# A change to a kernel

A Trainium2 kernel in raw Bass. Each change is traced through the code before it is run; then its result is given, and at the end why.

## The inputs

From the reference program:

~~~python
D_MODEL = 2048
BATCH = 1
SEQ = 512
DEPTH = 1
DEC_BATCH = 8
DEC_SEQ = 4
PAST_LEN = 4096
PAGE_SIZE = 128
D_RNN = D_MODEL // 2
RNN_HEADS = 8
RNN_HEAD_DIM = D_RNN // RNN_HEADS
RNN_CONV_W = 4
LRU_C = 8.0
D_CONV = D_MODEL // 2
CONV_W = 31
N_KEYS = 128
N_EXPERTS = N_KEYS * N_KEYS
PEER_HEADS = 8
PEER_TOPK = 16
D_KEY = 256
D_HALF = D_KEY // 2
PEER_BLOCK = 128
EPS = 1e-6
IN_COLS = 2 * D_RNN + 2 * D_CONV + 2 * D_MODEL
kernel_name = 'hawk_conformer_peer_hybrid_step'
_drawn_inputs = setup_inputs
def setup_inputs(seed: int = 0) -> dict:
    key = jax.random.key(seed)
    ks = jax.random.split(key, 32)
    nrm = jax.random.normal
    f32 = jnp.float32
    u_lam = jax.random.uniform(ks[10], (DEPTH, D_RNN), f32, 0.9, 0.999)
    sig_lam = u_lam ** (1.0 / LRU_C)
    lam = jnp.log(sig_lam) - jnp.log1p(-sig_lam)
    return {
        'x_prompt': nrm(ks[0], (BATCH, SEQ, D_MODEL), f32),
        'x_sample': nrm(ks[1], (DEC_BATCH, DEC_SEQ, D_MODEL), f32),
        'state_rnn_conv': nrm(ks[2], (DEPTH, DEC_BATCH, RNN_CONV_W - 1, D_RNN), f32),
        'state_rnn_h': 0.5 * nrm(ks[3], (DEPTH, DEC_BATCH, D_RNN), f32),
        'state_cm_conv': 0.5 * nrm(ks[4], (DEPTH, DEC_BATCH, CONV_W - 1, D_CONV), f32),
        'g_mix': 1.0 + 0.02 * nrm(ks[5], (DEPTH, D_MODEL), f32),
        'w_in': nrm(ks[6], (DEPTH, D_MODEL, IN_COLS), f32) * D_MODEL ** -0.5,
        'w_rconv': nrm(ks[7], (DEPTH, RNN_CONV_W, D_RNN), f32) * RNN_CONV_W ** -0.5,
        'b_rconv': 0.01 * nrm(ks[8], (DEPTH, D_RNN), f32),
        'w_r': nrm(ks[9], (DEPTH, RNN_HEADS, RNN_HEAD_DIM, RNN_HEAD_DIM), f32) * RNN_HEAD_DIM ** -0.5,
        'b_r': 0.01 * nrm(ks[11], (DEPTH, D_RNN), f32),
        'w_i': nrm(ks[12], (DEPTH, RNN_HEADS, RNN_HEAD_DIM, RNN_HEAD_DIM), f32) * RNN_HEAD_DIM ** -0.5,
        'b_i': 0.01 * nrm(ks[13], (DEPTH, D_RNN), f32),
        'lam': lam,
        'w_a': nrm(ks[14], (DEPTH, D_RNN, D_MODEL), f32) * D_RNN ** -0.5,
        'w_cconv': nrm(ks[15], (DEPTH, CONV_W, D_CONV), f32) * CONV_W ** -0.5,
        'b_cconv': 0.01 * nrm(ks[16], (DEPTH, D_CONV), f32),
        'ln_g': 1.0 + 0.02 * nrm(ks[17], (DEPTH, D_CONV), f32),
        'ln_b': 0.01 * nrm(ks[18], (DEPTH, D_CONV), f32),
        'w_b': nrm(ks[19], (DEPTH, D_CONV, D_MODEL), f32) * D_CONV ** -0.5,
        'w_out': nrm(ks[20], (DEPTH, D_MODEL, D_MODEL), f32) * D_MODEL ** -0.5,
        'g_ffn': 1.0 + 0.02 * nrm(ks[21], (DEPTH, D_MODEL), f32),
        'w_q': nrm(ks[22], (DEPTH, D_MODEL, PEER_HEADS * D_KEY), f32) * D_MODEL ** -0.5,
        'keys1': nrm(ks[23], (DEPTH, PEER_HEADS, N_KEYS, D_HALF), f32) * D_HALF ** -0.5,
        'keys2': nrm(ks[24], (DEPTH, PEER_HEADS, N_KEYS, D_HALF), f32) * D_HALF ** -0.5,
        'u_tab': nrm(ks[25], (DEPTH, N_EXPERTS, D_MODEL), f32) * D_MODEL ** -0.5,
        'v_tab': 0.25 * nrm(ks[26], (DEPTH, N_EXPERTS, D_MODEL), f32),
        'g_final': 1.0 + 0.02 * nrm(ks[27], (D_MODEL,), f32),
    }
def setup_inputs(seed=0):
    import zlib
    import numpy as np
    out = dict(_drawn_inputs(seed))
    spreads = {}
    factors = {'b_r': 21.518,
     'b_i': 8.0,
     'b_cconv': 4.781,
     'ln_g': 4.267,
     'ln_b': 7.125,
     'g_ffn': 3.164,
     'g_final': 7.938}
    for name, (base, spread) in spreads.items():
        noise = np.random.default_rng([zlib.crc32(name.encode()), seed]).standard_normal(out[name].shape)
        drawn = base * np.exp(spread * noise) if base else spread * noise
        out[name] = __import__('jax').numpy.asarray(drawn.astype(out[name].dtype))
    for name, factor in factors.items():
        out[name] = (out[name] * factor).astype(out[name].dtype)
    return out
~~~

## The kernel

This version passes the check below. Parts that the changes do not touch are left out, as marked.

~~~python
import concourse.bass as bass
from concourse import mybir
from contextlib import ExitStack
F32 = mybir.dt.float32
F32R = mybir.dt.float32r
I32 = mybir.dt.int32
U32 = mybir.dt.uint32
ALU = mybir.AluOpType
ACT = mybir.ActivationFunctionType
AX = mybir.AxisListType
P = 128
D = 2048
DC = D // P
CH = 1024
CC = CH // P
TP = 512
NB, NS = 8, 4
TS = NB * NS
T = TP + TS
TH = T // 2
TX = TP + P
NT = TX // P
RW, CW = 4, 31
RPAD = RW - 1 + NS
CPAD = CW - 1 + NS
RFLAT = RW - 1 + TP + NB * RPAD
CFLAT = CW - 1 + TP + NB * CPAD
SCAN = TP + NB * (NS + 1)
# ... lines 29 to 37 left out
NA, NBT = P + TS, 3 * P
COLS = (slice(NBT, T), slice(0, NBT))
WIDTH = (NA, NBT)
TILES = (slice(0, 2), slice(2, 5))
# ... lines 42 to 54 left out
PER_CHUNK = 20 + CW + 4
# ... lines 56 to 58 left out
PIECE = KP * P
R_WR, R_BR, R_BRG, R_BIG, R_LAM = 0, 4, 5, 6, 7
R_WC, R_BC, R_LNG, R_LNB, R_GM = 8, 39, 40, 41, 42
R_SRC, R_SH, R_N = 44, 68, 76
# ... lines 63 to 70 left out
class Steps:
    def __init__(self, eng, sem):
        self.eng, self.sem, self.base, self.n = eng, sem, 0, 0
    def mark(self, ins):
        ins.then_inc(self.sem, 1)
        self.n += 1
    def link(self, ins, alone=False):
        self.mark(ins)
# ... lines 79 to 81 left out
    def before(self, back):
        self.eng.wait_ge(self.sem, self.base + self.n + 1 - back)
# ... lines 84 to 91 left out
def hybrid_step(nc, x_prompt, x_sample, state_rnn_conv, state_rnn_h, state_cm_conv, g_mix, w_in,
# ... lines 93 to 106 left out
    with ExitStack() as ctx:
# ... lines 108 to 113 left out
        def region(at, n, dt=F32):
            regions.append(nc.alloc_sbuf_tensor_at(f"region{len(regions)}", [P, n], dt, offset=ARENA_AT + 4 * at))
            return regions[-1][:, :]
        o_w = 2 * DC * T
        o_2 = o_w + 8 * PIECE
        o_3 = o_2 + NT * D
# ... lines 120 to 123 left out
        xh = region(0, DC * T, F32R).rearrange("p (k t) -> p k t", t=T)
        xl = region(DC * T, DC * T, F32R).rearrange("p (k t) -> p k t", t=T)
        xh_f, xl_f = xh.bitcast(F32), xl.bitcast(F32)
        wlo_t = region(o_w, 4 * PIECE, F32R)
        whi_t = region(o_w + 4 * PIECE, 4 * PIECE, F32R)
        wlo = [wlo_t[:, s * PIECE:(s + 1) * PIECE] for s in range(4)]
        whi = [whi_t[:, s * PIECE:(s + 1) * PIECE] for s in range(4)]
        wraw = [region(o_w + s * PIECE, PIECE) for s in range(4)]
        wide = [wraw[s].rearrange("p (k n) -> p k n", n=2 * P) for s in range(4)]
        whi_f = [whi[s].bitcast(F32) for s in range(4)]
        junk = region(0, D)
        xp = region(DC * T, DC * T).rearrange("p (k t) -> p k t", t=T)
        reg_d = region(o_2, NT * D)
        reg_c = region(o_3, NT * D)
        xt = reg_c.rearrange("p (t d) -> p t d", d=D)
        o_h = o_2 + 9896
        reg_h = region(o_h, 2 * CC * T + CC * E_N)
        ha = reg_h[:, 0:CC * T].rearrange("p (c t) -> p c t", t=T)
        dc = reg_h[:, CC * T:2 * CC * T].rearrange("p (c t) -> p c t", t=T)
        ex = reg_h[:, 2 * CC * T:2 * CC * T + CC * E_N].rearrange("p (c e) -> p c e", e=E_N)
        o_u = o_h + CC * T
        o_b = o_2 + 3072
        xa = region(0, 2 * D).rearrange("p (t d) -> p t d", d=D)
        xna = region(2 * D, 2 * D).rearrange("p (t d) -> p t d", d=D)
# ... lines 148 to 154 stand in the diff
        xnb = region(o_b, 3 * D).rearrange("p (t d) -> p t d", d=D)
        junk_n = [region(3 * D, D), region(o_h, D)]
        u_a = [region(at, D) for at in (o_w + 4 * PIECE, o_w + 6 * PIECE, o_u)]
        v_a = [region(at, D) for at in (o_u + D, o_u + 2 * D)]
        u_b = [region(at, D) for at in (o_w + 4 * PIECE, o_w + 6 * PIECE, o_u, 2 * D)]
        v_b = [region(at, D) for at in (o_u + D, o_u + 2 * D, 3 * D, o_2)]
        xfb = [region(at, D) for at in (o_w, o_w + 2 * PIECE, o_h)]
        xf = [xa[:, 0, :], xa[:, 1, :], xfb[0], xfb[1], xfb[2]]
        gffn = [region(o_u + 2 * D, D), region(o_2, D)]
        gfin = region(o_h + D, D)
        assert o_h + 2 * D <= o_u and o_u + 3 * D <= o_k and o_b + 3 * D <= o_h
        def xn_tile(u):
            return xna[:, u >> 3, :] if u < UNITS_A else xnb[:, (u - UNITS_A) >> 3, :]
        def xnt(g, k):
            return xnta[:, k, :] if g == 0 else xntb[k // CC][:, k % CC, :]
        def scores(u):
# ... lines 171 to 173 left out
            return xp[:, 2 * h:2 * h + 2, t * P:(t + 1) * P]
        reg_k = region(o_k, 2048)
        reg_f = region(o_f, 2 * TX)
        reg_g = region(o_g, 1216)
        keysT = reg_k.rearrange("p (s h k) -> p s h k", s=2, h=HEADS)
        diag = reg_k.rearrange("p (k m) -> p k m", m=P)
        rows = reg_d[:, 0:CH]
        cmrows = reg_d[:, CH:3 * CH].rearrange("p (a n) -> p a n", a=2)
        krows = reg_d[:, 3 * CH:5 * CH].rearrange("p (s h d) -> p s h d", s=2, h=HEADS)
        at = [0]
        def cut(n):
            at[0] += n
            return reg_d[:, at[0] - n:at[0]]
        yg, ig = cut(T), cut(T)
        xcv, bb, hh, acc31, sums = cut(576), cut(SCAN), cut(SCAN), cut(TP), cut(TS)
        rg, th, t1, t2, cg = (cut(T) for _ in range(5))
        assert 3072 <= at[0] - 5 * T and at[0] == 6032
        xrpad, glupad, aa = cut(576), cut(816), cut(SCAN)
        cmT = cut(CC * NB * (CW - 1)).rearrange("p (c e) -> p c e", c=CC)
        assert at[0] <= o_h - o_2
        spare_gate = region(o_b + 3 * D, NBT)
        assert o_b + 3 * D + NBT <= o_h
        sg = [(reg_f[:, 0:NBT], reg_f[:, NBT:2 * NBT]), (reg_f[:, 2 * NBT:3 * NBT], spare_gate)]
        blockT = [reg_f[:, j * NBT:(j + 1) * NBT] for j in range(2)]
        atm = [0]
        reg_m = region(o_m, ARENA - o_m)
# ... lines 200 to 209 left out
        par = par_t.rearrange("p (c r) -> p c r", r=R_N)
# ... lines 211 to 252 left out
        xp_ready, xb_again = sem("xp_ready"), sem("xb_again")
# ... lines 254 to 260 left out
        cg_ready, glu_ready, dc_ready = sem("cg_ready"), sem("glu_ready"), sem("dc_ready")
# ... lines 262 to 301 left out
        def _(sp):
            for t in range(NT - 1):
                sp.dma_start(xt[:, t, :], x_prompt[0, t * P:(t + 1) * P, :]).then_inc(x_in[t], 16)
            for g in range(4):
                sp.dma_start(xt[g * TS:(g + 1) * TS, NT - 1, :], xs_rows).then_inc(x_in[NT - 1], 16)
            for r, src in [(R_WR, w_rconv[0]), (R_BR, b_rconv), (R_BRG, b_r), (R_BIG, b_i), (R_LAM, lam),
                           (R_WC, w_cconv[0]), (R_BC, b_cconv), (R_LNG, ln_g), (R_LNB, ln_b),
                           (R_GM, g_mix.rearrange("l (a n) -> (l a) n", n=CH)),
                           (R_SRC, state_rnn_conv.rearrange("l b j n -> (l b j) n")), (R_SH, state_rnn_h[0])]:
                sp.dma_start(rows[r:r + src.shape[0], :], src).then_inc(rows_in, 16)
            def piece(s, w, half, col, free):
                sp.wait_ge(*free)
                part(sp)
                cols = bass.ds(col, P) if not isinstance(col, int) else slice(col, col + P)
# ... lines 316 to 330 left out
            def columns(w, col, ks, frees, s0=0):
                for n, free in enumerate(frees):
                    sp.wait_ge(*free)
                    part(sp)
                    cols = bass.ds(col, 2 * P) if not isinstance(col, int) else slice(col, col + 2 * P)
# ... lines 336 to 366 left out
            def rows_of_b():
                sp.wait_ge(gb_done, 2 * DC + 1)
                for t in range(3):
                    sp.dma_start(xp[:, :, t * P:(t + 1) * P],
# ... lines 371 to 390 left out
            for n, (dst, t) in enumerate(((y_prompt[0, 3 * P:4 * P, :], 0), (xs_out, 1), (y_prompt[0, 0:P, :], 2),
                                          (y_prompt[0, P:2 * P, :], 3), (y_prompt[0, 2 * P:3 * P, :], 4))):
                sp.wait_ge(y_ready, n + 1)
                sp.dma_start(dst, xf[t][0:TS, :] if t == 1 else xf[t]).then_inc(out_p, 16)
            sp.wait_ge(out_p, 16 * NT)
        @block.gpsimd
        def _(pool):
            step = Steps(pool, pool_step)
            step.link(nc.gpsimd.memset(ones, 1.0))
            step.link(nc.gpsimd.memset(small[:, 64:65], EPS))
            step.link(nc.gpsimd.memset(mask, 0.0))
            step.link(nc.gpsimd.memset(sel_t, 0.0))
            step.link(nc.gpsimd.affine_select(out=ident, in_=ident, compare_op=ALU.not_equal, fill=1.0,
                                              base=0, pattern=[[-1, P]], channel_multiplier=1))
            for g in range(4):
                q = slice(g * TS, (g + 1) * TS)
                step.link(nc.gpsimd.memset(mask[q, g:g + 1], 1.0))
                step.link(nc.gpsimd.tensor_copy(sel[q, 1, 0:TS], ident[q, q]))
            step.link(nc.gpsimd.iota(iota_s, pattern=[[1, TOPK]], base=0, channel_multiplier=0,
                                     allow_small_or_imprecise_dtypes=True))
            step.link(nc.gpsimd.memset(xrpad[:, 0:RW - 1], 0.0))
            step.link(nc.gpsimd.memset(glupad[:, 0:CW - 1], 0.0))
            nc.gpsimd.memset(aa, 0.0).then_inc(const_ready, 1)
            cm = state_cm_conv.rearrange("l (a b) j n -> a (l b j) n", a=2)
            for a in range(2):
                pool.dma_start(cmrows[0:NB * (CW - 1) // 2, a, :], cm[a]).then_inc(cm_in, 16)
            pool.dma_start(krows[:, 0], keys1.rearrange("l h k d -> k (l h) d")).then_inc(keys_in, 16)
            pool.dma_start(krows[:, 1], keys2.rearrange("l h k d -> k (l h) d")).then_inc(keys_in, 16)
            def gather(rows_ap, slot, landed, idx, k):
                part(pool)
                pool.indirect_dma_start(out=slot, out_offset=None, in_=rows_ap,
                                        in_offset=bass.IndirectOffsetOnAxis(ap=idx[:, k:k + 1], axis=0)
# ... lines 423 to 429 left out
            pool.wait_ge(xp_ready, 5)
            pool.dma_start(xa[:, 0, :], x_prompt[0, NBT:TP, :]).then_inc(x_again, 16)
            for g in range(4):
                pool.dma_start(xa[g * TS:(g + 1) * TS, 1, :], xs_rows).then_inc(x_again, 16)
# ... lines 434 to 474 left out
        def _(act):
# ... lines 476 to 484 left out
            def root(n, tiles=slice(0, NT)):
# ... lines 486 to 493 left out
            for b in range(2):
                last = nc.scalar.activation(par[:, 4 * b:4 * b + 4, :],
# ... lines 496 to 499 left out
            for k in range(DC):
                act.wait_ge(xT_done, k + 1)
                nc.scalar.activation(xh[:, k, :], ps[:, k % 4, 0:T], ACT.Copy,
                                     scale=par[:, k % CC, R_GM + k // CC:R_GM + k // CC + 1]).then_inc(xT_act, 1)
# ... lines 504 to 520 left out
            aa_s = aa[:, TP:SCAN].rearrange("p (b j) -> p b j", j=NS + 1)
            def one(ap, c):
                return ap[:, c:c + 1] if isinstance(c, int) else ap[:, bass.ds(c, 1)]
            def channel_chunk(c, more):
# ... lines 525 to 529 left out
                nc.scalar.activation(xr_s[:, :, RW - 1:RPAD],
                                     halves[0][:, 1, TP - TH:TH].rearrange("p (b s) -> p b s", s=NS), ACT.Copy)
                nc.scalar.activation(xr_s[:, :, 0:RW - 1],
                                     par[:, c, R_SRC:R_SH].rearrange("p (b j) -> p b j", j=RW - 1),
# ... lines 534 to 540 left out
                nc.scalar.activation(rg, ps[:, 0, 0:T], ACT.Sigmoid, bias=par[:, c, R_BRG:R_BRG + 1]).then_inc(rg_ready, 1)
                act.wait_ge(igate_done, c + 2)
                nc.scalar.activation(ig, ps[:, 1, 0:T], ACT.Sigmoid, bias=par[:, c, R_BIG:R_BIG + 1]).then_inc(ig_ready, 1)
# ... lines 544 to 547 left out
                nc.scalar.activation(aa_s[:, :, 1:NS + 1], rg[:, TP:T].rearrange("p (b s) -> p b s", s=NS),
# ... lines 549 to 568 left out
            def norm_squares(g):
                for c in range(CC):
# ... lines 571 to 573 left out
                    nc.scalar.activation(sqb[c % 2][:, COLS[g]], dc[:, c, COLS[g]], ACT.Square).then_inc(sq_ready, 1)
            def norm_root(g):
                act.wait_ge(sq_used, g * CC + CC)
                nc.scalar.activation(rg[:, COLS[g]], bank(3)[:, 0:WIDTH[g]], ACT.Sqrt, bias=eps,
                                     scale=1.0 / CH).then_inc(sd_ready, 1)
            def norm_silu(g):
                for c in range(CC):
                    act.wait_ge(scaled, g * CC + c + 1)
                    nc.scalar.activation(silu[g][:, c, :], dc[:, c, COLS[g]], ACT.Silu, scale=par[:, c, R_LNG:R_LNG + 1],
                                         bias=par[:, c, R_LNB:R_LNB + 1]).then_inc(silu_ready, 1)
# ... lines 584 to 593 left out
            act.dma_start(cc_s[0, :, 0:CW - 1 - NS, :], state_cm_conv[0, :, NS:CW - 1, :]).then_inc(out_a, 16)
# ... lines 595 to 600 left out
            for b in range(NB):
                act.dma_start(cc_s[0, b, CW - 1 - NS:CW - 1, :],
                              rows_out[E_CCS + b * NS:E_CCS + (b + 1) * NS, :]).then_inc(out_a, 16)
# ... lines 604 to 615 left out
            def widen(g, j, src):
                if g == 0:
                    nc.scalar.activation(blockT[j][:, 0:P], src[:, 0:P], ACT.Copy)
                    return nc.scalar.activation(
                        blockT[j][:, P:2 * P].rearrange("p (g t) -> p g t", g=4),
                        src[:, P:NA].unsqueeze(1).to_broadcast([P, 4, TS]), ACT.Copy)
                return nc.scalar.activation(blockT[j], src[:, 0:NBT], ACT.Copy)
# ... lines 623 to 626 left out
            def square_rows(g):
                for j in range(2):
                    act.wait_ge(x1_ready[j], CC * (g + 1) + 1)
                if g == 1:
                    act.dma_start(x1_d.rearrange("p (k t) -> p k t", t=NBT), xp[:, :, 0:NBT]).then_inc(x1_out, 16)
                for t in range(TILES[g].start, TILES[g].stop):
# ... lines 633 to 635 left out
                    else:
                        nc.scalar.activation(junk_n[1].rearrange("p (k n) -> p k n", n=P), xp[:, :, (t - 2) * P:(t - 1) * P],
# ... lines 638 to 640 left out
            def channels_out(g):
                for k in range(0, DC, 2):
                    act.wait_ge(xT_done, DC * (g + 1) + k + 1)
                    nc.scalar.activation(xnt(g, k), bank(4 + k % 4)[:, 0:WIDTH[g]], ACT.Copy).then_inc(xT_act, 1)
            def head(g, h):
# ... lines 646 to 649 left out
                for j in range(2):
                    act.wait_ge(s_done[j], HEADS * g + h + 2)
                    if g == 0:
                        nc.scalar.activation(xp[:, 2 * h + j, NBT:TP], bank(2 + j)[:, 0:P], ACT.Copy).then_inc(s_read[j], 1)
                    else:
                        nc.scalar.activation(xp[:, 2 * h + j, 0:NBT], bank(2 + j)[:, 0:NBT], ACT.Copy).then_inc(s_read[j], 1)
# ... lines 656 to 673 left out
            def expert_steps(first, end):
                for p in range(first, end):
# ... lines 676 to 691 left out
            channels_out(0)
            act.wait_ge(out_a, 16 * (6 + NB))
# ... lines 694 to 700 left out
            for i in range(PAIRS):
                first, end = steps_branch(i)
                expert_steps(first, first + 4)
                gates(1, i)
                expert_steps(first + 4, end)
# ... lines 706 to 709 left out
            channels_out(1)
# ... lines 711 to 715 left out
            def final_squares(t):
                act.wait_ge(ssq_ready, 2 * NT + t)
                nc.scalar.activation(xp[:, :, 0:P], xf[t].rearrange("p (k n) -> p k n", n=P), ACT.Square,
                                     accum_out=ssq[:, t:t + 1]).then_inc(ssq_ready, 1)
            for u in range(UNITS_B):
# ... lines 721 to 724 left out
                if u == TIDY:
# ... lines 726 to 729 left out
                    root(4, slice(0, NT - 1))
# ... lines 731 to 733 left out
            root(5, slice(NT - 1, NT))
        @block.vector
        def _(dve):
# ... lines 737 to 740 left out
            step = Steps(dve, dve_step)
            mark, link = step.mark, step.link
            stt, tt, ts_ = nc.vector.scalar_tensor_tensor, nc.vector.tensor_tensor, nc.vector.tensor_scalar
            dve.wait_ge(rms_sqrt, 1)
            link(nc.vector.reciprocal(rstd, rstd))
            for t in range(NT):
                ts_(xt[:, t, :], xt[:, t, :], rstd[:, t:t + 1], None, ALU.mult).then_inc(xn_ready, 1)
            for k in range(DC):
                dve.wait_ge(xT_act, k + 1)
                stt(out=xl[:, k, :], in0=ps[:, k % 4, 0:T],
                    scalar=par[:, k % CC, R_GM + k // CC:R_GM + k // CC + 1], in1=xh_f[:, k, :],
                    op0=ALU.mult, op1=ALU.subtract).then_inc(xT_dve, 1)
            dve.wait_ge(staged_read, 1)
            lam_c = par[:, :, R_LAM]
            stt(out=sp_a, in0=lam_c, scalar=-1.0, in1=lam_c, op0=ALU.mult, op1=ALU.max).then_inc(lam_abs, 1)
            dve.wait_ge(exp_lam, 1)
            link(ts_(sp_c, sp_b, 2.0, None, ALU.add))
            link(nc.vector.reciprocal(sp_c, sp_c))
            link(tt(sp_b, sp_b, sp_c, ALU.mult))
            link(tt(sp_c, sp_b, sp_b, ALU.mult))
            link(ts_(sp_d, sp_c, 1.0 / 17, None, ALU.mult))
            for n in (15, 13, 11, 9, 7, 5, 3):
                link(stt(out=sp_d, in0=sp_d, scalar=1.0 / n, in1=sp_c, op0=ALU.add, op1=ALU.mult))
            link(stt(out=sp_d, in0=sp_d, scalar=1.0, in1=sp_b, op0=ALU.add, op1=ALU.mult))
            link(ts_(sp_a, lam_c, -1.0, 0.0, ALU.mult, ALU.max))
            link(stt(out=sp_d, in0=sp_d, scalar=2.0, in1=sp_a, op0=ALU.mult, op1=ALU.add))
            link(ts_(cpos, sp_d, LRU_C, None, ALU.mult))
            ts_(cneg, sp_d, -LRU_C, None, ALU.mult).then_inc(lru_ready, 1)
            xr_s = xrpad[:, RW - 1 + TP:RFLAT].rearrange("p (b j) -> p b j", j=RPAD)
            gl_s = glupad[:, CW - 1 + TP:CFLAT].rearrange("p (b j) -> p b j", j=CPAD)
            aa_s = aa[:, TP:SCAN].rearrange("p (b j) -> p b j", j=NS + 1)
            bb_s = bb[:, TP:SCAN].rearrange("p (b j) -> p b j", j=NS + 1)
            hh_s = hh[:, TP:SCAN].rearrange("p (b j) -> p b j", j=NS + 1)
            xc_s = xcv[:, TP + RW - 1:TP + RW - 1 + NB * RPAD].rearrange("p (b j) -> p b j", j=RPAD)[:, :, 0:NS]
            def bs(ap):
                return ap.rearrange("p (b s) -> p b s", s=NS)
# ... lines 777 to 779 left out
            def short_conv(c):
                dve.wait_ge(xr_padded, c + 1)
                mark(nc.vector.tensor_copy(ex[:, c, E_RCP:E_RCP + 3], xrpad[:, TP:TP + RW - 1]))
                mark(nc.vector.tensor_copy(ex[:, c, E_RCS:E_RCS + 24].rearrange("p (b j) -> p b j", j=3),
                                           xr_s[:, :, NS:RPAD]))
                dve.wait_ge(igate_done, c + 1)
                link(ts_(xcv[:, 0:n4], xrpad[:, 0:n4], par[:, c, R_WR:R_WR + 1], par[:, c, R_BR:R_BR + 1],
                         ALU.mult, ALU.add))
                for k in range(1, RW):
                    ins = stt(out=xcv[:, 0:n4], in0=xrpad[:, k:k + n4], scalar=par[:, c, R_WR + k:R_WR + k + 1],
                              in1=xcv[:, 0:n4], op0=ALU.mult, op1=ALU.add)
# ... lines 791 to 793 left out
            def recurrence_and_unit(c):
                dve.wait_ge(decay_ready, c + 1)
                mark(tt(t1[:, 0:TP], aa[:, 0:TP], aa[:, 0:TP], ALU.mult))
                link(tt(bs(t1[:, TP:T]), aa_s[:, :, 1:NS + 1], aa_s[:, :, 1:NS + 1], ALU.mult))
                stt(out=t1, in0=t1, scalar=1.0, in1=th, op0=ALU.add, op1=ALU.mult).then_inc(beta2_ready, 1)
                dve.wait_ge(xcv_ready, c + 2)
                dve.wait_ge(ig_ready, c + 2)
                mark(tt(bb[:, 0:TP], ig[:, 0:TP], xcv[:, 0:TP], ALU.mult))
                mark(tt(bb_s[:, :, 1:NS + 1], bs(ig[:, TP:T]), xc_s, ALU.mult))
                link(nc.vector.tensor_copy(bb_s[:, :, 0], par[:, c, R_SH:R_N]))
                dve.wait_ge(beta_ready, c + 1)
                mark(tt(bb[:, 0:TP], bb[:, 0:TP], t2[:, 0:TP], ALU.mult))
                link(tt(bb_s[:, :, 1:NS + 1], bb_s[:, :, 1:NS + 1], bs(t2[:, TP:T]), ALU.mult))
                link(nc.vector.tensor_tensor_scan(out=hh, data0=aa, data1=bb, initial=0.0, op0=ALU.mult, op1=ALU.add))
                mark(nc.vector.tensor_copy(ex[:, c, E_HP:E_HP + 1], hh[:, TP - 1:TP]))
                mark(nc.vector.tensor_copy(ex[:, c, E_HS:E_N], hh_s[:, :, NS]))
                dve.wait_ge(yg_ready, c + 1)
                mark(tt(ha[:, c, 0:TP], hh[:, 0:TP], yg[:, 0:TP], ALU.mult))
                tt(bs(ha[:, c, TP:T]), hh_s[:, :, 1:NS + 1], bs(yg[:, TP:T]), ALU.mult).then_inc(ha_ready, 1)
                dve.wait_ge(ca_done, c + 2)
                dve.wait_ge(cg_ready, c + 2)
                mark(nc.vector.tensor_copy(gl_s[:, :, 0:CW - 1], cmT[:, c, :].rearrange("p (b j) -> p b j", j=CW - 1)))
                mark(tt(glupad[:, CW - 1:CW - 1 + TH], halves[2][:, 0, :], cg[:, 0:TH], ALU.mult))
                mark(tt(glupad[:, CW - 1 + TH:CW - 1 + TP], halves[2][:, 1, 0:TP - TH], cg[:, TH:TP], ALU.mult))
                tt(gl_s[:, :, CW - 1:CPAD], bs(halves[2][:, 1, TP - TH:TH]), bs(cg[:, TP:T]), ALU.mult).then_inc(glu_ready, 1)
                dve.wait_ge(glu_ready, c + 2)
                mark(nc.vector.tensor_copy(ex[:, c, E_CCP:E_CCP + 30], glupad[:, TP:TP + CW - 1]))
                mark(nc.vector.tensor_copy(ex[:, c, E_CCS:E_CCS + TS].rearrange("p (b j) -> p b j", j=NS),
                                           gl_s[:, :, CW - 1:CPAD]))
            def low(pair, use):
                for s in PAIR[pair]:
                    dve.wait_ge(hi_ready[s], use + 1)
                    tt(wlo[s], wraw[s], whi_f[s], ALU.subtract).then_inc(lo_ready[s], 1)
            def long_conv(c, prod, other, splits=()):
                def tap(k):
                    return par[:, c, R_WC + k:R_WC + k + 1]
                windows = bass.AP(glupad.tensor, gl_s.offset, [list(gl_s.ap[0]), [CPAD, NB], [1, NS], [1, CW]])
                taps = par[:, c, R_WC:R_WC + CW].unsqueeze(1).unsqueeze(1).to_broadcast([P, NB, NS, CW])
                products = prod.rearrange("p (b s k) -> p b s k", s=NS, k=CW)
                even, odd = dc[:, c, 0:TP], other
                mark(ts_(even, glupad[:, 0:TP], tap(0), par[:, c, R_BC:R_BC + 1], ALU.mult, ALU.add))
                mark(ts_(odd, glupad[:, 1:1 + TP], tap(1), None, ALU.mult))
                mark(tt(products, windows, taps, ALU.mult))
                for k in range(2, CW):
                    run = odd if k % 2 else even
                    step.before(2)
                    mark(stt(out=run, in0=glupad[:, k:k + TP], scalar=tap(k), in1=run, op0=ALU.mult, op1=ALU.add))
                    if k == 2:
                        step.before(2)
                        mark(nc.vector.tensor_reduce(sums, products.rearrange("p b s k -> p (b s) k"), AX.X, ALU.add))
                    for at_tap, pair, use in splits:
                        if k == at_tap:
# ... lines 846 to 851 stand in the diff
                step.enter(c, PER_CHUNK)
                short_conv(c + 1)
                long_conv(c, reg_f[:, 0:TS * CW], acc31, ((3, 0, c * 2 + 3), (11, 1, c * 2 + 3), (24, 0, c * 2 + 4)))
                recurrence_and_unit(c + 1)
                low(1, c * 2 + 4)
                step.leave(CC - 2)
            short_conv(CC - 1)
            long_conv(CC - 2, reg_f[:, 0:TS * CW], acc31, ((3, 0, 2 * CC - 1), (11, 1, 2 * CC - 1)))
# ... lines 860 to 866 stand in the diff
                dve.wait_ge(mean_read, g + 1)
                for c in range(CC):
                    tt(dc[:, c, COLS[g]], dc[:, c, COLS[g]], t1[:, COLS[g]], ALU.add).then_inc(centered, 1)
            def norm_scale(g):
                dve.wait_ge(sd_ready, g + 1)
                link(nc.vector.reciprocal(cg[:, COLS[g]], rg[:, COLS[g]]))
                for c in range(CC):
                    tt(dc[:, c, COLS[g]], dc[:, c, COLS[g]], cg[:, COLS[g]], ALU.mult).then_inc(scaled, 1)
            def merge(g, m):
                n, row = WIDTH[g], DC * g + m
                ga_, gb_ = sg[row % 2][0][:, 0:n], sg[row % 2][1][:, 0:n]
                dve.wait_ge(sga_ready, row + 3)
                dve.wait_ge(ba_done, row - row % 2 + 3)
                tt(ga_, bank(4 * (row % 2) + 2)[:, 0:n], ga_, ALU.mult).then_inc(a_gated, 1)
                dve.wait_ge(sgb_ready, row + 3)
# ... lines 882 to 894 stand in the diff
            norm_scale(1)
            for m in range(4, DC):
                merge(0, m)
            def add_rows(g, j):
                dve.wait_ge(outX_done[j % 2], CC * g + j // 2 + 2)
                if g == 0:
                    col = xa[:, :, j * P:(j + 1) * P]
                    tt(col, col, bank(2 + j % 2)[:, 0:2 * P].rearrange("p (t n) -> p t n", n=P),
                       ALU.add).then_inc(x1_ready[j % 2], 1)
                else:
                    tt(xp[:, j, 0:NBT], xp[:, j, 0:NBT], bank(2 + j % 2)[:, 0:NBT], ALU.add).then_inc(x1_ready[j % 2], 1)
            def normalise_rows(g):
                dve.wait_ge(rms_sqrt, 2 + g)
                link(nc.vector.reciprocal(rstd[:, TILES[g]], rstd[:, TILES[g]]))
                dve.wait_ge(gffn_in, 16 * (g + 1))
                for t in range(TILES[g].start, TILES[g].stop):
                    if g == 0:
                        stt(out=xna[:, t, :], in0=xa[:, t, :], scalar=rstd[:, t:t + 1], in1=gffn[0],
                            op0=ALU.mult, op1=ALU.mult).then_inc(xn_ready, 1)
                    else:
                        b = t - 2
                        stt(out=xnb[:, b, :].rearrange("p (k n) -> p k n", n=P), in0=xp[:, :, b * P:(b + 1) * P],
                            scalar=rstd[:, t:t + 1], in1=gffn[1].rearrange("p (k n) -> p k n", n=P),
                            op0=ALU.mult, op1=ALU.mult).then_inc(xn_ready, 1)
            def channels_out(g):
                for k in range(1, DC, 2):
                    dve.wait_ge(xT_done, DC * (g + 1) + k + 1)
                    nc.vector.tensor_copy(xnt(g, k), bank(4 + k % 4)[:, 0:WIDTH[g]]).then_inc(xT_dve, 1)
            def fifth_tile(h):
                for j in range(2):
                    dve.wait_ge(s_done[j], h + 2)
                    dve.wait_ge(s4_read[j], h + 1)
                    own = sc_s[:, h % 2, j, :]
                    stt(out=own, in0=bank(6 + j)[:, 0:P], scalar=mask[:, h // 2:h // 2 + 1], in1=own,
                        op0=ALU.mult, op1=ALU.add).then_inc(s4_read[j], 1)
            def top16(vals, spare, out_v, out_i):
                part(dve)
                link(nc.vector.max(out_v[:, 0:8], vals), alone=True)
                mark(nc.vector.max_index(out_i[:, 0:8], out_v[:, 0:8], vals))
# ... lines 934 to 936 left out
            def route(u):
                dve.wait_ge(staged_scores, u + 1)
                for s in range(2):
                    top16(scur[:, s, :], swork[:, s, :], top[:, s, :], topi[:, s, :])
                mark(nc.vector.tensor_copy(topf, topi))
                link(tt(cand.rearrange("p (a b) -> p a b", a=TOPK),
                        top[:, 0, :].unsqueeze(2).to_broadcast([P, TOPK, TOPK]),
                        top[:, 1, :].unsqueeze(1).to_broadcast([P, TOPK, TOPK]), ALU.add))
                top16(cand, cwork, sv, si)
                ts_(nmax, sv[:, 0:1], -1.0, None, ALU.mult).then_inc(top_ready, 1)
                mark(ts_(ab[:, 0, :], si, 4, None, ALU.logical_shift_right))
                link(ts_(ab[:, 1, :], si, 15, None, ALU.bitwise_and))
                link(nc.vector.tensor_copy(abf, ab.rearrange("p s k -> p (s k)")))
                eq3 = eq.rearrange("p (a c) -> p a c", c=TOPK)
                eq4 = eq.rearrange("p (s a c) -> p s a c", s=2, c=TOPK)
                link(tt(eq3, abf.unsqueeze(2).to_broadcast([P, 2 * TOPK, TOPK]),
                        iota_s.unsqueeze(1).to_broadcast([P, 2 * TOPK, TOPK]), ALU.is_equal))
                link(tt(eq4, eq4, topf.unsqueeze(2).to_broadcast([P, 2, TOPK, TOPK]), ALU.mult))
                link(nc.vector.tensor_reduce(ei.rearrange("p s k -> p (s k)"), eq3, AX.X, ALU.add))
                link(stt(out=idx_u[u % 2], in0=ei[:, 0, :], scalar=float(NK), in1=ei[:, 1, :],
                         op0=ALU.mult, op1=ALU.add))
                mark(nc.vector.tensor_copy(idx_all[:, u * TOPK:(u + 1) * TOPK], idx_u[u % 2]))
                dve.wait_ge(exp_ready, u + 1)
                link(nc.vector.reciprocal(ersum, esum))
                ts_(gate[u % 2], ex16, ersum, None, ALU.mult).then_inc(routed, 1)
            def expert_weights(u):
                dve.wait_ge(gelu_ready, u + 1)
                dve.wait_ge(routed, u + 1)
                tt(w_all[:, u * TOPK:(u + 1) * TOPK], gel, gate[u % 2], ALU.mult).then_inc(w_ready, 1)
            def dot_row(p):
                u, s = p // TOPK, p % SLOTS_U
                dve.wait_ge(ua_landed[s], 16 * (p // SLOTS_U + 1))
                stt(out=u_a[s], in0=u_a[s], scalar=1.0, in1=xn_tile(u), op0=ALU.mult, op1=ALU.mult,
                    accum_out=dots[u % 2][:, p % TOPK:p % TOPK + 1]).then_inc(dot_a, 1)
            def value_row(v):
# ... lines 972 to 976 left out
                stt(out=xf[u >> 3], in0=v_a[s], scalar=w_all[:, v:v + 1], in1=xf[u >> 3],
                    op0=ALU.mult, op1=ALU.add).then_inc(v_added, 1)
            def expert_steps(first, end):
                for p in range(first, end):
                    u, k = divmod(p, TOPK)
                    if p < ROWS_A:
                        dot_row(p)
                    if k == 1 and 0 < u <= UNITS_A:
                        expert_weights(u - 1)
                    if k == 3 and u < UNITS_A:
                        route(u + 1)
                    if p >= V_LAG:
                        value_row(p - V_LAG)
            dve.wait_ge(x_again, 16 * 5)
# ... lines 991 to 1002 stand in the diff
                expert_steps(*STEPS_Q[h])
            for i in range(PAIRS):
                first, end = steps_branch(i)
                expert_steps(first, first + 4)
                if i:
                    merge(1, 2 * i - 2)
                    merge(1, 2 * i - 1)
                expert_steps(first + 4, end)
            merge(1, DC - 2)
            merge(1, DC - 1)
            dve.wait_ge(xb_again, 16 * 3)
            for j in range(DC):
# ... lines 1015 to 1017 left out
            channels_out(1)
# ... lines 1019 to 1022 left out
            nc.vector.tensor_copy(xf[1][0:TS, :], acc[1][0:TS, :]).then_inc(fold_read, 1)
            def dot(u, k):
                s = k % SLOTS
                dve.wait_ge(ub_landed[s], u * (16 * TOPK // SLOTS) + 16 * (k // SLOTS + 1))
                stt(out=u_b[s], in0=u_b[s], scalar=1.0, in1=xn_tile(UNITS_A + u), op0=ALU.mult,
                    op1=ALU.mult, accum_out=dots[u % 2][:, k:k + 1]).then_inc(dot_b, 1)
            def add_unit(v):
# ... lines 1030 to 1032 left out
                tt(tile_v, tile_v, acc[v % 2], ALU.add).then_inc(acc_read, 1)
            def normalised(tiles, n):
                dve.wait_ge(rms_sqrt, n)
                link(nc.vector.reciprocal(rstd[:, tiles], rstd[:, tiles]))
                for t in range(tiles.start, tiles.stop):
                    stt(out=xf[t], in0=xf[t], scalar=rstd[:, t:t + 1], in1=gfin,
# ... lines 1039 to 1041 left out
            for u in range(UNITS_B):
                for k in range(TOPK):
# ... lines 1044 to 1046 left out
                    if k == 3 and u < UNITS_B - 1:
                        route(UNITS_A + u + 1)
                    if k == 5 and u > LEAD:
                        add_unit(u - LEAD - 1)
                if u == TIDY + 1:
                    normalised(slice(0, NT - 1), 4)
# ... lines 1053 to 1057 left out
            for n, k in enumerate(SHARED):
# ... lines 1059 to 1062 left out
                stt(out=xfb[2], in0=v_b[s], scalar=w_all[:, e:e + 1], in1=xfb[2],
                    op0=ALU.mult, op1=ALU.add).then_inc(end_added, 1)
            dve.wait_ge(end_added, len(SHARED))
            add_unit(last)
            normalised(slice(NT - 1, NT), 5)
        @block.tensor
        def _(pe):
# ... lines 1070 to 1081 left out
            def tokens_to_channels_all():
                pe.wait_ge(xn_ready, NT)
                for k in range(DC):
# ... lines 1085 to 1090 left out
                    tr(ps[:, k % 4, TP:T], xt[0:TS, NT - 1, k * P:(k + 1) * P],
                       ident[0:TS, 0:TS]).then_inc(xT_done, 1)
                pe.wait_ge(xT_act, DC)
                pe.wait_ge(xT_dve, DC)
            def tokens_to_channels(g):
                pe.wait_ge(xn_ready, NT + TILES[g].stop)
                for k in range(DC):
                    if k >= 4:
                        pe.wait_ge(xT_dve if k % 2 else xT_act, DC + CC * g + (k - 4) // 2 + 1)
                    if g == 0:
                        tr(bank(4 + k % 4)[:, 0:P], xna[:, 0, k * P:(k + 1) * P], ident)
                        last = tr(bank(4 + k % 4)[:, P:NA], xna[0:TS, 1, k * P:(k + 1) * P], ident[0:TS, 0:TS])
# ... lines 1103 to 1123 left out
            def product3(j, pair, n, ready=None):
                for half, s in enumerate(PAIR[pair]):
                    pe.wait_ge(lo_ready[s], n + 1)
                    for q in range(KP):
# ... lines 1128 to 1130 left out
                        hi, lo = whi[s][:, q * P:(q + 1) * P], wlo[s][:, q * P:(q + 1) * P]
                        for a in range(2):
                            h = slice(a * TH, (a + 1) * TH)
                            mm(halves[j][:, a, :], hi, xh[:, k, h], start=(k == 0), stop=False)
                            mm(halves[j][:, a, :], hi, xl[:, k, h], start=False, stop=False)
                            last = mm(halves[j][:, a, :], lo, xh[:, k, h], start=False, stop=(k == DC - 1))
# ... lines 1137 to 1153 left out
            xc_s = xcv[:, TP + RW - 1:TP + RW - 1 + NB * RPAD].rearrange("p (b j) -> p b j", j=RPAD)[:, :, 0:NS]
            with pe.Fori(0, CC) as c:
# ... lines 1156 to 1164 left out
                for s, (read, done) in enumerate(((xr_padded, rgate_done), (yg_ready, igate_done))):
                    pe.wait_ge(read, c + 1)
                    mm(ps[:, s, 0:TP], gw[:, s, :], xcv[:, 0:TP], start=True, stop=True)
                    mm(ps[:, s, TP:T].rearrange("p (b s) -> p b s", s=NS), gw[:, s, :], xc_s,
# ... lines 1169 to 1171 left out
            def xp_of(g):
                return lambda k: xp[:, k, COLS[g]]
            def ha_of(g):
                return lambda k: ha[:, k, COLS[g]]
            def silu_of(g):
                return lambda k: silu[g][:, k, :]
# ... lines 1178 to 1186 left out
            def gate_b(g, i):
                pe.wait_ge(sgb_ready, i * 2 + (DC * g + 2))
                product_pair(banks(1), 0, 4, i * 3 + (USES_CC + USES_G * g + 1), g, xp_of(g), w_used).then_inc(gb_done, 2)
# ... lines 1190 to 1195 left out
            def branch_pair(g, i):
                gate_a(g, i)
                gate_b(g, i)
                branch_a(g, i)
                branch_b(g, i)
            def norm_mean(g):
                for c in range(CC):
                    last = mm(bank(3)[:, 0:WIDTH[g]], ones, dc[:, c, COLS[g]], start=(c == 0), stop=(c == CC - 1))
                last.then_inc(mean_done, 1)
            def norm_squares(g):
                sqb = (th, t2)
                for c in range(CC):
                    pe.wait_ge(sq_ready, g * CC + c + 1)
                    last = mm(bank(3)[:, 0:WIDTH[g]], ones, sqb[c % 2][:, COLS[g]], start=(c == 0), stop=(c == CC - 1))
                    last.then_inc(sq_used, 1)
            pe.wait_ge(xp_ready, 1)
# ... lines 1212 to 1214 left out
            gate_b(0, 0)
            pe.wait_ge(cg_ready, CC + 1)
            pe.wait_ge(ha_ready, CC + 1)
            pe.wait_ge(dc_ready, CC)
            for c in range(CC):
                last = tr(ps[0:E_N, 3, c * P:(c + 1) * P], ex[:, c, :], ident)
            last.then_inc(exT_done, 1)
            pe.wait_ge(ig_ready, CC + 1)
            norm_mean(0)
            pe.wait_ge(exT_read, 1)
            branch_a(0, 0)
            pe.wait_ge(mean_read, 1)
            norm_squares(0)
# ... lines 1228 to 1236 stand in the diff
            gate_a(0, 2)
            pe.wait_ge(merged_ready, 6)
            norm_squares(1)
            gate_b(0, 2)
            branch_a(0, 2)
            pe.wait_ge(sd_ready, 2)
            branch_b(0, 2)
            with pe.Fori(3, PAIRS) as i:
                branch_pair(0, i)
            def back_to_tokens(g, j):
                pe.wait_ge(outT_ready[j % 2], CC * g + j // 2 + 2)
                pe.wait_ge(x1_ready[j % 2], CC * g + j // 2 + 1)
# ... lines 1249 to 1251 left out
            def score(g, h, j):
                pe.wait_ge(qT_ready[j], HEADS * g + h + 2)
                pe.wait_ge(s_read[j], HEADS * g + h + 1)
                pe.wait_ge(s4_read[j], (h if g == 0 else HEADS) + 1)
                for t in range(2 + g):
                    out = bank(6 + j)[:, 0:P] if g == 0 and t == 1 else bank(2 + j)[:, t * P:(t + 1) * P]
                    last = mm(out, blockT[j][:, t * P:(t + 1) * P], keysT[:, j, h, :], start=True, stop=True)
                last.then_inc(s_done[j], 1)
            def second_half(g):
# ... lines 1261 to 1266 left out
                    product_pair((bank(n), bank(n + 1)), 0, 4, USES_CC + USES_G * g + 3 * PAIRS + i, g,
                                 merged_of(g), out_used).then_inc(out_done, 1)
                    if i:
                        back_to_tokens(g, 2 * i - 2)
                        back_to_tokens(g, 2 * i - 1)
                back_to_tokens(g, DC - 2)
                back_to_tokens(g, DC - 1)
                tokens_to_channels(g)
                for h in range(HEADS):
                    n = 4 * (h % 2)
                    if h >= 2:
                        for j in range(2):
# ... lines 1279 to 1287 stand in the diff
                    pe.wait_ge(s4_read[j], HEADS + 1)
                    pe.wait_ge(s_read[j], HEADS * (g + 1) + 1)
                    pe.wait_ge(qT_ready[j], HEADS * (g + 1) + 1)
            second_half(0)
            pe.wait_ge(xp_ready, 5)
            with pe.Fori(0, DC // 2) as i:
                branch_pair(1, i)
            second_half(1)
            pe.wait_ge(v_added, ROWS_A)
            for b in range(4):
                last = mm(acc[1][0:TS, b * 512:(b + 1) * 512], sel[:, 1, 0:TS], xf[1][:, b * 512:(b + 1) * 512],
                          start=True, stop=True)
            last.then_inc(fold_done, 1)
# ... lines 1301 to 1319 left out
_OUTS = [(1, TP, D), (NB, NS, D), (1, 1, RW - 1, CH), (1, 1, CH), (1, 1, CW - 1, CH),
         (1, NB, RW - 1, CH), (1, NB, CH), (1, NB, CW - 1, CH)]
# ... lines 1322 to 1336 left out
~~~

## The check

Each version is built for the chip and then run in the instruction-level simulator with its race detector on. The run must end, and the outputs must be finite and agree with the reference within bounds. A version can fail by a data race, a semaphore race, a deadlock, NaN or inf, wrong values, a read of memory that it has not written, or a refusal by the build. The simulator fills memory that was never written with NaN and refuses most reads of bytes that still belong to an earlier tile.

## Change 1, to the kernel above

~~~diff
--- before.py
+++ after.py
@@ -148,7 +148,7 @@
         sc_s = region(4 * D, 2 * 2 * NK).rearrange("p (n s k) -> p n s k", s=2, k=NK)
         merged = [region(2 * D, DC * NA).rearrange("p (m t) -> p m t", t=NA),
                   region(o_b, DC * NBT).rearrange("p (m t) -> p m t", t=NBT)]
-        silu = [region(o_2 + 6032, CC * NA).rearrange("p (c t) -> p c t", t=NA),
+        silu = [region(o_2 + 7936, CC * NA).rearrange("p (c t) -> p c t", t=NA),
                 region(o_2, CC * NBT).rearrange("p (c t) -> p c t", t=NBT)]
         xnta = region(o_b, DC * NA).rearrange("p (k t) -> p k t", t=NA)
         xntb = [region(at, CC * NBT).rearrange("p (k t) -> p k t", t=NBT) for at in (o_2, o_h)]
@@ -846,6 +846,36 @@
                             low(pair, use)
                 link(ts_(dc[:, c, TP:T], sums, par[:, c, R_BC:R_BC + 1], None, ALU.add))
                 tt(even, even, odd, ALU.add).then_inc(dc_ready, 1)
+            def last_conv(first, end, lo, hi):
+                c = CC - 1
+                def tap(k):
+                    return par[:, c, R_WC + k:R_WC + k + 1]
+                even, odd = dc[:, c, lo:hi], acc31[:, lo:hi]
+                products = reg_d[:, 0:TS * CW].rearrange("p (b s k) -> p b s k", s=NS, k=CW)
+                for k in range(first, end):
+                    run = odd if k % 2 else even
+                    src = glupad[:, k + lo:k + hi]
+                    if k == 0:
+                        mark(ts_(even, src, tap(0), par[:, c, R_BC:R_BC + 1], ALU.mult, ALU.add))
+                    elif k == 1:
+                        mark(ts_(odd, src, tap(1), None, ALU.mult))
+                    else:
+                        step.before(2)
+                        mark(stt(out=run, in0=src, scalar=tap(k), in1=run, op0=ALU.mult, op1=ALU.add))
+                    if lo and k == 4:
+                        windows = bass.AP(glupad.tensor, gl_s.offset, [list(gl_s.ap[0]), [CPAD, NB], [1, NS], [1, CW]])
+                        taps = par[:, c, R_WC:R_WC + CW].unsqueeze(1).unsqueeze(1).to_broadcast([P, NB, NS, CW])
+                        step.before(1)
+                        mark(tt(products, windows, taps, ALU.mult))
+                    if lo and k == 6:
+                        step.before(2)
+                        mark(nc.vector.tensor_reduce(sums, products.rearrange("p b s k -> p (b s) k"), AX.X, ALU.add))
+                if end == CW:
+                    step.before(1)
+                    if lo:
+                        mark(ts_(dc[:, c, TP:T], sums, par[:, c, R_BC:R_BC + 1], None, ALU.add))
+                        step.before(1)
+                    tt(even, even, odd, ALU.add).then_inc(dc_ready, 1)
             short_conv(0)
             recurrence_and_unit(0)
             with dve.Fori(0, CC - 2) as c:
@@ -860,7 +890,7 @@
             recurrence_and_unit(CC - 1)
             dve.wait_ge(cb_done, CC + 1)
             tt(xp[:, :, COLS[0]], xh_f[:, :, COLS[0]], xl_f[:, :, COLS[0]], ALU.add).then_inc(xp_ready, 1)
-            long_conv(CC - 1, reg_d[:, 0:TS * CW], acc31)
+            last_conv(0, CW, NBT, TP)
             def norm_center(g):
                 dve.wait_ge(mean_done, g + 1)
                 ts_(t1[:, COLS[g]], bank(3)[:, 0:WIDTH[g]], -1.0 / CH, None, ALU.mult).then_inc(mean_read, 1)
@@ -882,13 +912,19 @@
                 dve.wait_ge(bb_done, row - row % 2 + 3)
                 link(tt(gb_, bank(4 * (row % 2) + 3)[:, 0:n], gb_, ALU.mult))
                 tt(merged[g][:, m, :], ga_, gb_, ALU.add).then_inc(merged_ready, 1)
+            def join_parts(quarters):
+                for q in quarters:
+                    k = slice(4 * q, 4 * q + 4)
+                    tt(xp[:, k, COLS[1]], xh_f[:, k, COLS[1]], xl_f[:, k, COLS[1]], ALU.add).then_inc(xp_ready, 1)
             norm_center(0)
-            for q in range(4):
-                k = slice(4 * q, 4 * q + 4)
-                tt(xp[:, k, COLS[1]], xh_f[:, k, COLS[1]], xl_f[:, k, COLS[1]], ALU.add).then_inc(xp_ready, 1)
+            last_conv(0, 12, 0, NBT)
             norm_scale(0)
+            join_parts((0, 1, 2, 3))
+            last_conv(12, 18, 0, NBT)
             merge(0, 0)
             merge(0, 1)
+            last_conv(18, CW, 0, NBT)
+            dve.wait_ge(dc_ready, CC + 1)
             norm_center(1)
             merge(0, 2)
             merge(0, 3)
@@ -991,12 +1027,12 @@
             for j in range(DC):
                 add_rows(0, j)
             normalise_rows(0)
+            channels_out(0)
             link(nc.vector.memset(sc_s, 0.0))
+            fifth_tile(0)
+            route(0)
             link(nc.vector.memset(xa[TS:2 * TS, 1, :], 0.0))
             link(nc.vector.memset(xa[2 * TS:4 * TS, 1, :], 0.0))
-            channels_out(0)
-            fifth_tile(0)
-            route(0)
             fifth_tile(1)
             for h in range(2, HEADS):
                 fifth_tile(h)
@@ -1228,9 +1264,10 @@
             pe.wait_ge(sd_ready, 1)
             branch_b(0, 0, ready=silu_ready)
             gate_a(0, 1)
+            gate_b(0, 1)
             pe.wait_ge(merged_ready, 4)
+            pe.wait_ge(dc_ready, CC + 1)
             norm_mean(1)
-            gate_b(0, 1)
             branch_a(0, 1)
             pe.wait_ge(mean_read, 2)
             branch_b(0, 1)
@@ -1279,9 +1316,9 @@
                             pe.wait_ge(qT_ready[j], HEADS * g + h)
                     product_pair((bank(n), bank(n + 1)), 0, 4, USES_CC + USES_G * g + 4 * PAIRS + h, g,
                                  xnt_of(g), q_used).then_inc(q_done, 1)
-                    if h:
-                        score(g, h - 1, 0)
-                        score(g, h - 1, 1)
+                    if h > 1 or h == g:
+                        score(g, h - 1 + (h == 0), 0)
+                        score(g, h - 1 + (h == 0), 1)
                 score(g, HEADS - 1, 0)
                 score(g, HEADS - 1, 1)
                 for j in range(2):
~~~

### Trace

**Step 1. Hunks in order.**
(a) `silu[0]` moves from `o_2 + 6032` to `o_2 + 7936`; size CC*NA = 8*160 = 1280 words.
(b) New `last_conv(first, end, lo, hi)`: reads `glupad`, writes `dc[:, 7, lo:hi]`, `acc31[:, lo:hi]` and, where `lo` is not 0, `reg_d[:, 0:992]`, `sums` and `dc[:, 7, TP:T]`; increments `dve_step` and `dc_ready`.
(c) `long_conv(CC - 1, ...)` becomes `last_conv(0, CW, NBT, TP)`.
(d) DVE: the conv of columns 0:384 goes in three parts (0-12, 12-18, 18-31) among `norm_center(0)`, `norm_scale(0)` and the first merges; the xp join moves behind `norm_scale(0)`; a wait on `dc_ready` CC+1 is added.
(e) DVE: `channels_out(0)`, `fifth_tile(0)` and `route(0)` move ahead of the `xa` memsets, `channels_out(0)` also ahead of the `sc_s` memset.
(f) PE: `gate_b(0, 1)` moves before `norm_mean(1)`, with a new `dc_ready` wait.
(g) PE: for g = 0, `score(0, 0, j)` is issued after the first query product.

**Step 2. Layout for (a).** Counting the cuts: yg 0-544, ig 544-1088, xcv 1088-1664, bb to 2216, hh to 2768, acc31 2768-3280, sums to 3312, rg to 3856, th to 4400, t1 to 4944, t2 to 5488, cg to 6032. This matches the assert. Then xrpad 6032-6608, glupad 6608-7424, aa 7424-7976, cmT 7976-9896. The old silu[0] (6032-7312) covered most of glupad, which must now outlive `norm_silu(0)`. The new one is 7936-9216: the tail of aa and part of cmT. `spare_gate` begins at o_b + 6144 = o_2 + 9216, so the two abut without overlap.

**Step 3. Does anyone still need aa or cmT when ACT writes silu[0]?** aa is last read by the scan in `recurrence_and_unit(7)`, which is a `link`. cmT is last read by the `gl_s` copy there, which is marked. ACT writes silu[0] only after `act.wait_ge(scaled, g * CC + c + 1)`. Those increments follow `norm_scale(0)`, long after `step.before(1)` in the first `last_conv` has waited for every earlier mark. At the far end, `merged[1]` and `xnb` cover o_2+3072 to o_2+9216, so they overlap the new place exactly as they overlapped the old one, and they belong to g = 1. `xnta` ends at o_2+5632. The move is ordered.

**Step 4. First `last_conv`, lo = 384, hi = 512.** k=0 and k=1 write even and odd; k=2 has `before(2)`, so all marks but the latest are done and k=0 is complete. k=4: after its stt, `before(1)`, then the products are marked. k=5: `before(2)` leaves only the products outstanding, and k=3 is done. k=6: `before(2)` completes the products; after the stt, another `before(2)` still covers them, so the reduce reads finished products. k=8 needs k=6: the marks are k6, reduce, k7, and only k7 may be outstanding. At the end `before(1)`, then dc[TP:T] from `sums`, `before(1)`, then even + odd increments `dc_ready`. The products lie in 0-992 over yg and ig, whose writers were waited for by `yg_ready` and `ig_ready`. acc31 starts at 2768.

**Step 5. Is the `dc_ready` count right?** Increments: six in the loop, one in `long_conv(CC - 2)`, one here: 8. PE waits `dc_ready, CC` = 8 before `norm_mean(0)`, which reads columns 384:544. Chunk 7 has 384:512 and 512:544 written by then, the latter completed before the incrementing instruction. The ninth increment comes from `last_conv(18, CW, 0, NBT)`, so CC+1 = 9 is reachable and cannot pass early.

**Step 6. The split parts, lo = 0.** Part one writes dc[7, 0:384] and acc31[0:384]. Meanwhile PE, ACT and `norm_center(0)`/`norm_scale(0)` touch dc columns 384:544 only; t1, th, t2, rg and cg are separate cuts. Resuming at k=12: the last marks are k10, k11 and the linked reciprocal, so `before(2)` covers k10 and k11. Resuming at k=18, two marks from the merges lie between, so k16 and k17 are covered. `lo and k == 4` is false, so the products and TP:T are not recomputed. The whole range k = 0..30 is run once. The final sum waits for all marks. glupad is intact because of Step 2; silu[1] (0-3072) overlaps acc31 but is written after `norm_scale(1)`, later in DVE order.

**Step 7. The join, moved.** It reads xh and xl in columns 0:384 and writes xp in place of xl. `merged[0]` sits over xh at 4096-6656; the first merge still follows the join. Pool overwrites xa only after `xp_ready` 5, reached after the fourth quarter. PE waits `xp_ready` 5 only before g = 1. Could `norm_scale(0)` now depend on the join? It waits `sd_ready` 1, which comes from ACT's root on `sq_used`, from squares of centred data; no printed link goes through the join's `xp_ready` increments. ACT's gate lines are left out, so nothing is claimed of them.

**Step 8. PE cycle for (f).** `gate_b(0, 1)` waits `sgb_ready` 2+2 = 4, the gate for row 1. `merge(0, 1)` also waits `row + 3` = 4, so the following `merged_ready` 4 already needed it. Then `dc_ready` 9 comes after DVE's merges 0 and 1, which need only `branch_a(0, 0)` and `branch_b(0, 0)`, both earlier on PE. `norm_center(1)` then waits `mean_done` 2, which PE can now supply. Merges 2 and 3 give `merged_ready` 6 before `norm_squares(1)`. No cycle. The weight order gate_a, gate_b, branch_a, branch_b is unchanged, since the norm matmuls use `ones`.

**Step 9. Banks.** The merges read banks 2, 3, 6 and 7; `norm_mean(1)` overwrites bank 3. Does a merge still read it? `merged_ready` 4 stands before it. `gate_b` writes `banks(1)`, whose definition is left out; its `sgb_ready` wait guards ACT's read of the earlier pair.

**Step 10. Hunk (e).** `channels_out(0)` writes xnta and reads PSUM, not `sc_s`. `sc_s` (8192-8704) is past xna (4096-8192) and is zeroed by a `link` before `fifth_tile(0)` accumulates in it. The xa rows 32:128 of tile 1 are read by `normalise_rows(0)` earlier, and next by `value_row`, inside `expert_steps` after both linked memsets. PE transposes `xna[0:TS, 1, ...]`, not xa. The start partitions 32 and 64 are as before.

**Step 11. Hunk (g).** For g = 0: h=0 gives index 0-1+1 = 0; h=1 fails both tests; h=2 gives 1; h=7 gives 6; then 7 at the end. For g = 1: h=0 none, h=1 gives 0, h=2 gives 1. Each head is scored once, in order. `score(0, 0, j)` waits `qT_ready` 2, `s_read` 1 and `s4_read` 1; the first is met by ACT widening head 0 after the first `q_done`, which PE has already issued. It writes banks 2, 3, 6 and 7. Are 6 and 7 still being copied by `channels_out`? The query product consumes every channel k, so all copies out of 4-7 must precede it; the exact wait is in left-out lines. Banks 2 and 3 were read by `add_rows`, finished before `xn_ready`. At h=2 the `qT_ready` 2 wait is already met.

**Step 12. Weighing.** No fault follows from the printed lines. The riskiest new access is the late glupad read in `last_conv(18, CW, 0, NBT)` once ACT has filled silu[0]; `silu = [region(o_2 + 7936, ...` closes it, and the result is guarded by `pe.wait_ge(dc_ready, CC + 1)`. The remaining doubt is the unseen ACT order and the unseen places of some buffers. The forecast is a pass.

Verdict before the run: it passes the check (chance of passing: 88 in 100).

### Result

The version passed the check. It also gave the right result on a Trainium2 chip.

## Why change 1 passed

A near version read memory that it had not written, or went out of bounds:

~~~text
RuntimeError: Attempt to read data for sbuf tensor region0_49 (id: 7) accessed memory that's potentially conflicting with
  - region16_65 (line 115, 
~~~

From that version to this one:

~~~diff
--- before.py
+++ after.py
@@ -920,11 +920,11 @@
             last_conv(0, 12, 0, NBT)
             norm_scale(0)
-            last_conv(12, CW, 0, NBT)
+            join_parts((0, 1, 2, 3))
+            last_conv(12, 18, 0, NBT)
             merge(0, 0)
             merge(0, 1)
+            last_conv(18, CW, 0, NBT)
             dve.wait_ge(dc_ready, CC + 1)
-            join_parts((0, 1))
             norm_center(1)
-            join_parts((2, 3))
             merge(0, 2)
             merge(0, 3)
@@ -1265,8 +1265,8 @@
             branch_b(0, 0, ready=silu_ready)
             gate_a(0, 1)
+            gate_b(0, 1)
             pe.wait_ge(merged_ready, 4)
             pe.wait_ge(dc_ready, CC + 1)
             norm_mean(1)
-            gate_b(0, 1)
             branch_a(0, 1)
             pe.wait_ge(mean_read, 2)
~~~

The join reads `xh_f[:, k, COLS[1]]` in the same words where the merges write. `merged = [region(2 * D, DC * NA)` puts row 0 at words 4096-4256 and row 1 at 4256-4416. `xh` chunk k starts at 544k, so columns 0:384 of chunk 7 are 3808-4192 and those of chunk 8 are 4352-4736. Row 0 covers columns 288:384 of chunk 7, and row 1 covers columns 0:64 of chunk 8. The line that keeps this right is `join_parts((0, 1, 2, 3))`, issued before `merge(0, 0)` on the same engine.

The near version ran `merge(0, 0)` and `merge(0, 1)` first, then `join_parts((0, 1))` and `join_parts((2, 3))`. Its message names a read of `region0`, conflicting with `region16`. Counting the printed `region` calls gives `xh` as region 0 and `merged[0]` as region 16. The read refused is likely the second quarter, which holds chunk 7. Both merges precede it in the printed order, so the chip would likely add merged values into `xp` there (not run).

The deciding rule comes from the message and the printed offsets: the simulator refuses most reads of bytes under an old name once another region has written them, until they are written again under the old name.

The trace in hindsight. Step 7 decided it: "`merged[0]` sits over xh at 4096-6656; the first merge still follows the join". That is the hazard the near version met. Step 12 ranked the late `glupad` read higher, though the near message points to Step 7's overlap.

Step 8 is false in "which need only `branch_a(0, 0)` and `branch_b(0, 0)`": `merge` also waits `sga_ready` and `sgb_ready` at row + 3, so the gates count too; for rows 0 and 1 `gate_b(0, 0)` stands earlier on PE.

Steps 7, 9 and 11 rested partly on left-out lines: the ACT gate order, `banks(1)`, and the query product's wait. The pass shows no fault there in the simulator; the chip result was right as well.

To carry over. When a join or copy is moved among writes to a region laid over its source, compute the word ranges chunk by chunk and check that every read of the old data is issued before the first overlapping write, and that a wait or an explicit drain that covers the read stands between them, as the `link` in `merge` does here.
